# A change to a kernel

A Trainium2 kernel in Tile for eight cores. Each change is traced through the code before it is run; then its result is given, and at the end why.

## The inputs

From the reference program:

~~~python
D_MODEL = 1024
BATCH = 1
SEQ = 512
DEPTH = 2
GRID_W = 64
CTX_LEN = 256
EPS = 1e-6
CONV_DIM = 512
CONV_K = 31
MLSTM_HEADS = 4
MLSTM_DIM = 1024
MLSTM_HEAD_DIM = MLSTM_DIM // MLSTM_HEADS
MLSTM_CHUNK = 64
M_INIT = -1e30
ATTN_HEADS = 8
ATTN_KV_HEADS = 2
ATTN_GROUP = ATTN_HEADS // ATTN_KV_HEADS
ATTN_HEAD_DIM = 64
ATTN_DIM = ATTN_HEADS * ATTN_HEAD_DIM
KV_DIM = ATTN_KV_HEADS * ATTN_HEAD_DIM
Q_BLOCK = 128
ROPE_THETA = 10000.0
D_FF = 2816
FFN_CONV_K = 3
N_BRANCH = 3
IN_SIZES = (2 * CONV_DIM, 3 * MLSTM_DIM, MLSTM_DIM, 4 * MLSTM_HEADS, ATTN_DIM, KV_DIM, KV_DIM, N_BRANCH * D_MODEL)
N_IN = sum(IN_SIZES)
kernel_name = "hybrid_conv_mlstm_gqa_prefix_dit_block"
_drawn_inputs = setup_float32
def setup_float32(seed: int = 0) -> dict:
    key = jax.random.key(0)
    ks = jax.random.split(key, 32)
    f32 = jnp.float32
    D = D_MODEL
    L = DEPTH
    def nrm(i, shape, scale):
        return jax.random.normal(ks[i], shape, f32) * scale
    fb = jnp.linspace(3.0, 6.0, MLSTM_HEADS, dtype=f32)
    zh = jnp.zeros((MLSTM_HEADS,), f32)
    gate_base = jnp.concatenate([zh, fb, zh, fb])
    return {
        "x": nrm(0, (BATCH, SEQ, D), 1.0),
        "c": nrm(1, (BATCH, D), 1.0),
        "ctx": nrm(2, (BATCH, CTX_LEN, D), 1.0),
        "c_ctx": nrm(3, (D,), 1.0),
        "ada_w": nrm(4, (L, D, 6 * D), 0.5 * D ** -0.5),
        "ada_b": nrm(5, (L, 6 * D), 0.02),
        "norm1_w": 1.0 + nrm(6, (L, D), 0.02),
        "norm2_w": 1.0 + nrm(7, (L, D), 0.02),
        "w_in": nrm(8, (L, D, N_IN), D ** -0.5),
        "branch_gate_b": nrm(9, (L, N_BRANCH * D), 0.02),
        "conv_dw_w": nrm(10, (L, CONV_K, CONV_DIM), CONV_K ** -0.5),
        "conv_dw_b": nrm(11, (L, CONV_DIM), 0.02),
        "conv_ln_w": 1.0 + nrm(12, (L, CONV_DIM), 0.02),
        "conv_ln_b": nrm(13, (L, CONV_DIM), 0.02),
        "w_conv_out": nrm(14, (L, CONV_DIM, D), CONV_DIM ** -0.5),
        "mlstm_gate_b": gate_base + nrm(15, (L, 4 * MLSTM_HEADS), 0.1),
        "mlstm_norm_w": 1.0 + nrm(16, (L, MLSTM_DIM), 0.02),
        "w_mlstm_out": nrm(17, (L, MLSTM_DIM, D), MLSTM_DIM ** -0.5),
        "q_norm_w": 1.0 + nrm(18, (L, ATTN_HEAD_DIM), 0.02),
        "k_norm_w": 1.0 + nrm(19, (L, ATTN_HEAD_DIM), 0.02),
        "w_attn_out": nrm(20, (L, ATTN_DIM, D), ATTN_DIM ** -0.5),
        "w_out": nrm(21, (L, D, D), D ** -0.5),
        "ffn_w_up": nrm(22, (L, D, 2 * D_FF), D ** -0.5),
        "ffn_conv_w": nrm(23, (L, FFN_CONV_K, 2 * D_FF), FFN_CONV_K ** -0.5),
        "ffn_conv_b": nrm(24, (L, 2 * D_FF), 0.02),
        "ffn_w_down": nrm(25, (L, D_FF, D), D_FF ** -0.5),
    }
def setup_float32(seed=0):
    import zlib
    import numpy as np
    out = dict(_drawn_inputs(seed))
    spreads = {}
    factors = {'norm1_w': 7.08,
     'norm2_w': 6.32,
     'branch_gate_b': 8.0,
     'conv_dw_b': 8.0,
     'conv_ln_w': 8.0,
     'conv_ln_b': 8.0,
     'mlstm_norm_w': 8.0,
     'q_norm_w': 8.0,
     'k_norm_w': 8.0,
     'ffn_conv_b': 6.809}
    for name, (base, spread) in spreads.items():
        noise = np.random.default_rng([zlib.crc32(name.encode()), seed]).standard_normal(out[name].shape)
        drawn = base * np.exp(spread * noise) if base else spread * noise
        out[name] = jnp.asarray(drawn.astype(out[name].dtype))
    for name, factor in factors.items():
        out[name] = (out[name] * factor).astype(out[name].dtype)
    return out
def setup_inputs():
    return {k: jnp.asarray(v).astype(jnp.bfloat16) for k, v in setup_float32(0).items()}
~~~

## The kernel

This version passes the check below. Parts that the changes do not touch are left out, as marked.

~~~python
import numpy as np
import ml_dtypes
import concourse.bass as bass
from concourse import mybir
BF = mybir.dt.bfloat16
H = mybir.dt.float16
F32 = mybir.dt.float32
ACTF = mybir.ActivationFunctionType
ALU = mybir.AluOpType
AXX = mybir.AxisListType.X
RG = [list(range(8))]
ALL8 = ("core_a", "core_b", "hbm")
EPS = 1e-6
P = 128
# ... lines 15 to 17 left out
R_BGB, R_LNW, R_LNB, R_CDB, R_DW, R_MN = 0, 3, 7, 11, 12, 43
NB = 44
F_W, F_B, NF = 0, 18, 24
C_Q, C_K, C_V, C_AV, C_G, C_AQ, C_AK, C_CA, C_CG, C_MO, C_BG = (
# ... lines 22 to 32 left out
def _constants():
    i = np.arange(P)
    ident = np.eye(P, dtype=np.float32)
# ... lines 36 to 63 left out
def kernel(tc, ins, outs):
    nc = tc.nc
    V, G, T = nc.vector, nc.gpsimd, nc.tensor
# ... lines 67 to 74 left out
    with es:
        es.enter_context(nc.allow_low_precision(reason="16-bit stages feeding 16-bit matmuls"))
        cp = es.enter_context(tc.sbuf_pool(name="const", bufs=1))
        wp = es.enter_context(tc.sbuf_pool(name="weights", bufs=1))
        ap_ = es.enter_context(tc.sbuf_pool(name="acts", bufs=1))
        rp = es.enter_context(tc.sbuf_pool(name="rot", bufs=2))
        psA = es.enter_context(tc.psum_pool(name="psA", bufs=3))
        psB = es.enter_context(tc.psum_pool(name="psB", bufs=2))
        psM = es.enter_context(tc.psum_pool(name="psM", bufs=3))
        def pa(name="pa"):
            return psA.tile([P, 512], F32, name=name, tag="A")
        def pb(name="pb"):
            return psB.tile([P, 512], F32, name=name, tag="B")
        def pm(name="pm"):
            return psM.tile([P, 512], F32, name=name, tag="M")
# ... lines 90 to 94 left out
        def v8(ap, n):
            return ap.rearrange("p (r t) -> p r t", t=n)
        nosync = mybir.DependencyInfo(mybir.DependencyClass.NoSync, mybir.DependencyReason.DATA)
        class Act:
            load, phase = None, []
            def _do(self, i):
                if self.load is not None:
                    tc.add_manual_dep(i.ins, self.load.ins.name, nosync, reason="table order")
                self.phase.append(i)
                return i
            def table(self, name):
                i = nc.scalar.preload_act_table_set(name)
                for j in self.phase:
                    tc.add_manual_dep(i.ins, j.ins.name, nosync, reason="table order")
                self.load, self.phase = i, []
            def activation(self, out, in_, func, **k):
                i = nc.scalar.activation(out, in_, func, **k)
                return self._do(i) if func in (ACTF.Exp, ACTF.Ln, ACTF.Tanh, ACTF.Silu) else i
            def copy(self, *a, **k):
                return nc.scalar.copy(*a, **k)
        S = Act()
        def set_log():
            S.table("natural_log_exp_and_others")
        def set_exp():
            S.table("exp_and_others")
        def set_silu():
            S.table("silu_and_others")
        def after(first, then):
            tc.add_manual_dep(then.ins, first.ins.name,
                              mybir.DependencyInfo(mybir.DependencyClass.Sync, mybir.DependencyReason.DATA),
                              reason="keep weight loads out of the exchange")
        class Queue:
            last = None
            def dma_start(self, **k):
                i = nc.sync.dma_start(**k)
                if self.last is not None:
                    tc.add_manual_dep(i.ins, self.last.ins.name, nosync, reason="load order")
# ... lines 132 to 134 left out
        wib = {}
# ... lines 136 to 175 left out
        def load_win(l):
            t = wp.tile([P, 8, C_MO], BF, name=f"wi{l}", tag="wi")
            wi[l] = t
            def ld(c0, n, off):
                return win_piece(l, t, c0, n, off)
            h = pid // 2
            kv = pid // 4
            first = ld(C_CA, 64, pid * 64)
            ld(C_CG, 64, pid * 64 + 512)
            g = wp.tile([P, 8, 16], BF, name=f"wg{l}", tag="wg")
            wg16[l] = g
            SP.dma_start(out=g[:], in_=ins["w_in"][l][:, 5120:5136].rearrange("(k p) n -> p k n", p=P))
            ld(C_V, 128, pid * 128 + 3072)
            ld(C_AV, 64, kv * 64 + 5776)
            second = ld(C_AQ, 64, pid * 64 + 5136)
            if l == 0:
                SP.dma_start(out=cf[:], in_=d_f32[:, :])
                SP.dma_start(out=cs16[:], in_=d_cs[:, :])
            ld(C_AK, 64, kv * 64 + 5648)
            ld(C_Q, 256, h * 256 + 1024)
            ld(C_K, 256, h * 256 + 2048)
            return first, second
        def load_wib(l):
            t = wp.tile([P, 8, 512], BF, name=f"wib{l}", tag="wib")
# ... lines 200 to 215 left out
        def load_ffn(l):
            wu[l] = wp.tile([P, 8, 704], BF, name=f"wu{l}", tag="wu")
            for h in range(2):
                d = SP.dma_start(out=wu[l][:, :, 352 * h:352 * h + 352],
                                 in_=ins["ffn_w_up"][l][:, bass.ds(pid * 352 + 2816 * h, 352)].rearrange("(k p) n -> p k n", p=P))
            wd[l] = wp.tile([P, 3, 1024], BF, name=f"wd{l}", tag="wd")
            SP.dma_start(out=wd[l][:, 0:2, :],
                         in_=ins["ffn_w_down"][l][bass.ds(pid * 352, 256), :].rearrange("(k p) n -> p k n", p=P))
            SP.dma_start(out=wd[l][0:96, 2, :], in_=ins["ffn_w_down"][l][bass.ds(pid * 352 + 256, 96), :])
            return d
# ... lines 226 to 228 left out
        xn = ap_.tile([96, 1024], BF, name="xn", tag="rs")
        sel = cp.tile([P, 4], F32, name="sel")
        gb16 = cp.tile([P, 2, 16], BF, name="gb16")
        for l in range(2):
            vb[l] = cp.tile([NB, P], BF, name=f"vb{l}")
            V.memset(vb[l][:], 0.0)
            vf[l] = cp.tile([NF, P], BF, name=f"vf{l}")
# ... lines 236 to 238 left out
        nc.scalar.dma_start(out=xn[0:32], in_=ins["ctx"][0])
        nc.scalar.dma_start(out=xn[32:96], in_=ins["x"][0])
# ... lines 241 to 244 left out
        gbf = ins["mlstm_gate_b"].rearrange("l n -> (l n)").unsqueeze(0).broadcast_to([P, 32])
        SP.dma_start(out=gb16[:].rearrange("p l n -> p (l n)"), in_=gbf)
        win0 = load_win(0)
        load_wib(0)
        load_vf(0)
        ident, eye2, rot, bones, ones = (cb[:, 0:128], cb[:, 128:192], cb[:, 192:320], cb[:, 320:448], cb[:, 448:576])
        identf, tri, msk = cf[:, 0:128], (cf[:, 128:256], cf[:, 256:384]), (cf[:, 384:512], cf[:, 512:640])
# ... lines 252 to 264 left out
        car = cp.tile([1, 64], F32, name="car")
        G.memset(car[:], -1e30)
        NU = 416
        ub = cp.tile([P, NU], H, name="ub")
        G.memset(ub[:], 0.0)
        avt = cp.tile([P, 6, 66], H, name="avt")
        G.memset(avt[:], 1.0)
        vv = cp.tile([P, 6, 130], H, name="vv")
        G.memset(vv[:], 1.0)
        identh = cp.tile([P, P], H, name="identh")
        V.tensor_copy(identh[:], ident)
        kta = cp.tile([P, 768], H, name="kta")
        G.memset(kta[:], 1.0)
        qta = cp.tile([P, 768], H, name="qta")
        xt = cp.tile([P, 8, 96], F32, name="xt")
        pst = psA.tile([P, 8, 96], BF, name="pst", tag="A")
        for k in range(8):
            T.transpose(pst[:, k, :], xn[0:96, k * P:(k + 1) * P], ident[0:96, 0:96])
        V.tensor_copy(xt[:], pst[:])
        vta, vt, vtf, wdg, mods, A1, A2, gbs = {}, {}, {}, {}, {}, {}, {}, {}
        def rsqrt_act(out, in_, scale):
            S.activation(out, in_, ACTF.Ln, bias=eps[0:in_.shape[0], :], scale=scale)
            S.activation(out, out, ACTF.Exp, scale=-0.5)
        def prep_va(l, anchor=None):
            n = NA
            ps = psA.tile([P, P], BF, name="psva", tag="A")
            i = T.transpose(ps[:, 0:n], va[l][0:n, :], ident[0:n, 0:n])
            if anchor is not None:
                tc.add_manual_dep(i.ins, anchor.ins.name, nosync, reason="not before")
# ... lines 294 to 304 stand in the diff
            t = cp.tile([P, NB], F32, name=f"vt{l}")
            vt[l] = t
            i = V.tensor_copy(t[:], ps[:, 0:NB])
            if behind is not None:
                tc.add_manual_dep(i.ins, behind.ins.name, nosync, reason="not before")
            V.tensor_scalar(t[:, R_BGB:R_BGB + 3], t[:, R_BGB:R_BGB + 3], 0.5, None, ALU.mult)
            V.tensor_scalar(t[:, R_MN:R_MN + 1], t[:, R_MN:R_MN + 1], 0.5, None, ALU.mult)
            w2 = cp.tile([P, 17, 2], BF, name=f"w2{l}")
            V.memset(w2[:], 0.0)
            for p, q, a, n, tap in ((0, 0, 1, 15, 1), (0, 1, 1, 16, 0), (1, 0, 0, 16, 0), (1, 1, 1, 15, 1)):
                V.tensor_scalar(w2[64 * p:64 * p + 64, a:a + n, q], t[0:64, R_DW + tap:R_DW + tap + 2 * n - 1:2], 0.5, None,
                                ALU.mult)
            wdg[l] = cp.tile([P, 34, 64], BF, name=f"wdg{l}", tag="wdg")
            V.tensor_tensor(wdg[l][:], bcast(eye2, 1, 34), bcast(w2[:].rearrange("p s q -> p (s q)"), 2, 64), ALU.mult)
        def prep_gates(l):
            tmp = rp.tile([P, 8, 4, 4], F32, name="gtmp", tag="w512", bufs=2)
            V.tensor_tensor(tmp[:].rearrange("p k a h -> p (k a) h"),
                            wg16[l][:].rearrange("p k (a h) -> p (k a) h", h=4),
                            bcast(sel[:], 1, 32), ALU.mult)
            V.tensor_reduce(wi[l][:, :, C_G:C_G + 4], tmp[:], AXX, ALU.add)
            tmp2 = rp.tile([P, 4, 4], F32, name="gtmp2")
            V.tensor_tensor(tmp2[:], gb16[:, l].rearrange("p (a h) -> p a h", h=4), bcast(sel[:], 1, 4), ALU.mult)
            gbs[l] = cp.tile([P, 4], F32, name=f"gbs{l}")
            V.tensor_reduce(gbs[l][:], tmp2[:], AXX, ALU.add)
        def exchange(out, in_, stream=None, **kw):
            with tc.collective(replica_groups=RG, shared_outs=[out], sems=1, stream=stream) as cc:
                (recv,) = cc.sems
                inc = cc.remote_dma_broadcast_einops(out, in_, remote_sem=recv, **kw)
                cc.wait_inc(recv, inc, acquire=[out])
        silu = cp.tile([P, 8, 4], H, name="silu")
        def prep_silu():
# ... lines 336 to 338 left out
            S.activation(ce[:], ce[:], ACTF.Exp, scale=-1.0)
            V.tensor_scalar(ce[:], ce[:], 1.0, None, ALU.add)
            V.reciprocal(ce[:], ce[:])
            V.tensor_tensor(ce[:], cT, ce[:], ALU.mult)
            V.tensor_copy(silu[:, :, 0:2], ce[:])
            V.tensor_tensor(silu[:, :, 2:4], ce[:], silu[:, :, 0:2], ALU.subtract)
        def ada(l):
            ps = pa("psada")
            for i in range(6):
                for k in range(8):
                    T.matmul(ps[:, 4 * i:4 * i + 4], wa[l][:, k, i * P:(i + 1) * P], silu[:, k, :],
                             start=(k == 0), stop=(k == 7))
            ms = cp.tile([P, 6, 2], F32, name=f"ms{l}")
            p3 = ps[:, 0:24].rearrange("p (i v) -> p i v", v=4)
            V.tensor_tensor(ms[:], p3[:, :, 2:4], bcast(vta[l][:, A_ADAB:A_ADAB + 6], 2, 2), ALU.add)
            done = V.tensor_tensor(ms[:], ms[:], p3[:, :, 0:2], ALU.add)
            gm = cp.tile([P, 8, 12], F32, name=f"gm{l}")
            exchange(gm[:], ms[:].rearrange("p i v -> p (i v)"), stream="m", repeat="R p f -> S p R f")
            return gm, done
        def prep_mods(l, gm):
            m = gm[:].rearrange("p r w -> p (r w)").rearrange("p (c k v) -> p c k v", c=6, k=8)
            mods[l] = m
            for D, c, r in ((A1, 1, A_N1), (A2, 4, A_N2)):
                D[l] = cp.tile([P, 8, 2], F32, name=f"A{c}{l}")
                V.scalar_tensor_tensor(D[l][:], m[:, c], 1.0, bcast(vta[l][:, r:r + 8], 2, 2), ALU.add, ALU.mult)
        def norm_gather(l, which, t0, late_mod=False):
            Tn = 96 - t0
            A, shc = ((A1, 0), (A2, 3))[which - 1]
            segs = [(0, 32 - t0, Tn)] + ([(1, 0, 32)] if t0 == 0 else [])
            g = ap_.tile([P, 8, 8, Tn], H, name=f"G{which}{l}", tag="g")
            sq = rp.tile([P, 8, 96], BF, name="sq", tag="b96", bufs=3)
            ps = pa("psn")
            for hf in range(2):
                hs = slice(4 * hf, 4 * hf + 4)
                S.activation(sq[:, hs, 0:Tn], xt[:, hs, t0:96], ACTF.Square)
                for k in range(4 * hf, 4 * hf + 4):
                    T.matmul(ps[:, 0:Tn], ones, sq[:, k, 0:Tn], start=(k == 0), stop=(k == 7))
            r = rp.tile([P, 96], F32, name="rn")
            rsqrt_act(r[:, 0:Tn], ps[:, 0:Tn], 1.0 / 1024)
            xa = ap_.tile([P, 8, 96], F32, name=f"xa{which}{l}", tag="rs")
            if late_mod:
                V.tensor_tensor(xa[:], xt[:], bcast(r[:], 1, 8), ALU.mult)
            src = xa[:, :, 0:Tn] if late_mod else xt[:, :, t0:96]
            for v, a, b in segs:
                V.tensor_tensor(xa[:, :, a:b], src[:, :, a:b], bcast(A[l][:, :, v], 2, b - a), ALU.mult)
            if not late_mod:
                V.tensor_tensor(xa[:, :, 0:Tn], xa[:, :, 0:Tn], bcast(r[:, 0:Tn], 1, 8), ALU.mult)
            hs_ = rp.tile([P, 8, Tn], H, name=f"hs{Tn}", tag="b96", bufs=3)
            for v, a, b in segs:
                done = V.tensor_tensor(hs_[:, :, a:b], xa[:, :, a:b], bcast(mods[l][:, shc, :, v], 2, b - a), ALU.add)
            exchange(g[:], hs_[:], repeat="R p k t -> S p R k t")
            return g, done
# ... lines 391 to 393 left out
        gm, done = ada(0)
        after(done, win0[0])
        prep_mods(0, gm)
        g_first, done = norm_gather(0, 1, 0, True)
# ... lines 398 to 407 left out
        def layer(l, g):
            want = l == 0
            t0 = 0 if want else 32
            Tn = 96 - t0
            xs, cs_ = slice(32 - t0, Tn), slice(0, 32 - t0)
            W = wi[l]
# ... lines 414 to 422 left out
            pmm = [None]
            def proj(c0, n, do_c=True, px_=pm, pc_=pm):
                Wt = W
                if c0 >= C_MO:
                    Wt, c0 = wib[l], c0 - C_MO
                px = px_("px")
                for k in range(8):
                    T.matmul(v8(px[0:n, :], 64), Wt[:, k, c0:c0 + n], g[:, :, k, 32:96], start=(k == 0), stop=(k == 7))
                pc = None
                if do_c:
                    pc = pc_("pc")
                    for k in range(8):
                        pmm[0] = T.matmul(v8(pc[0:n, 0:256], 32), Wt[:, k, c0:c0 + n], g[:, :, k, 0:32], start=(k == 0), stop=(k == 7))
                return px, pc
            rx = ap_.tile([P, 8, 6, Tn], H, name=f"rx{l}", tag="q23")
            prep_gates(l)
            set_exp()
            px, pc = proj(C_CA, 128, want)
# ... lines 441 to 469 left out
            for pr in range(3):
                ps = pm("psvg")
                for j in range(2):
                    b = pr * 2 + j
                    for k in range(8):
                        mm = T.matmul(ps[:, 196 * j:196 * j + 196], gl[k][:, b * P:(b + 1) * P], W[:, k, C_V:C_V + 196], start=(k == 0), stop=(k == 7))
# ... lines 476 to 479 left out
            anchors = [mm]
# ... lines 481 to 499 left out
            fc = ap_.tile([P, 2, 6], F32, name=f"fc{l}", tag="fc")
# ... lines 501 to 517 left out
            mr = ap_.tile([64, P], F32, name=f"mr{l}", tag="mr")
            V.tensor_scalar(mr[:], loc[:], cc_[:, 0:1], None, ALU.max)
            mbt = ap_.tile([P, 2, 768], F32, name=f"mb{l}", tag="mb")
            mb = [mbt[:, d, :] for d in range(2)]
# ... lines 522 to 534 left out
            V.tensor_tensor(b[:], p3[:], sinT, ALU.mult)
            V.tensor_tensor(qta[0:64, 256:768], a[0:64], b[0:64], ALU.add)
            V.tensor_tensor(kta[0:64, 256:768], a[64:128], b[64:128], ALU.add)
            V.tensor_copy(qta[0:64, 0:256], ay[1][0:64, 0:256])
            V.tensor_copy(kta[0:64, 0:256], ay[1][64:128, 0:256])
            core = ap_.tile([P, 6144], H, name=f"core{l}", tag="gl")
            snd = core[:, 0:16 * Tn].rearrange("p (r b t) -> p r b t", r=8, b=2)
# ... lines 542 to 544 left out
            ptx = ap_.tile([P, 2, 6, 512], H, name=f"PTx{l}", tag="q01")
            def conv_diag():
                for _, o, n, tt, tn in segs:
                    ps = pm("pcv")
                    m = n // 2
                    for j in range(17):
                        T.matmul(ps[:, 0:m], wdg[l][:, 2 * j:2 * j + 2, :].rearrange("p q c -> p (q c)"),
                                 ub[:, o + j - 8:o + j - 8 + m], start=(j == 0), stop=(j == 16))
                    for q in range(2):
                        S.activation(snd[0:64, :, 0, tt][:, :, q:tn:2], v8(ps[64 * q:64 * q + 64, 0:m], tn // 2), ACTF.Identity,
                                     bias=vt[l][64 * q:64 * q + 64, R_CDB:R_CDB + 1])
                exchange(rx[0:64, :, 0, :], snd[0:64, :, 0, :], stream="c", rearrange="R p S t -> S p R t")
            conv_diag()
            nm = ap_.tile([P, 6], F32, name=f"nm{l}", tag="nm")
            for qb in range(0 if want else 2, 6):
                p1 = pb("s1")
                T.matmul(p1[:, 0:256], qta[0:64, qb * P:(qb + 1) * P], kta[0:64, 0:256], start=True, stop=True)
                V.reduce_max(nm[:, qb:qb + 1], p1[:, 0:256], AXX)
                if qb >= 2:
                    p2 = pb("s2")
                    T.matmul(p2[:], qta[0:64, qb * P:(qb + 1) * P], kta[0:64, 256:768], start=True, stop=True)
                    t = rp.tile([P, 1], F32, name="nm2")
                    V.reduce_max(t[:], p2[:], AXX)
                    V.tensor_tensor(nm[:, qb:qb + 1], nm[:, qb:qb + 1], t[:], ALU.max)
            for lo, nb in ((256, 4), (0, 2)) if want else ((256, 4),):
                pr_ = pb("pnm")
                for j in range(nb):
                    T.transpose(pr_[0:1, j * P:(j + 1) * P], nm[:, lo // P + j:lo // P + j + 1], identf)
                V.tensor_scalar(qta[64:65, lo:lo + nb * P], pr_[0:1, 0:nb * P], -1.0, None, ALU.mult)
            def attention(lo, nb):
                n = nb * P
                kbs = 6 if lo else 2
                pe = []
                for kb in range(kbs):
                    p1 = pb("sT")
                    T.matmul(p1[:, 0:n], kta[0:65, kb * P:(kb + 1) * P], qta[0:65, lo:lo + n], start=True, stop=True)
                    e = (pe_x if lo else pe_c)[:, kb, :]
                    S.activation(e[:, 0:n], p1[:, 0:n], ACTF.Exp)
                    pe.append(e)
                po = pb("po")
                for i in range(nb):
                    for kb in range(kbs):
                        T.matmul(po[:, 65 * i:65 * i + 65], pe[kb][:, i * P:(i + 1) * P], avt[:, kb, 0:65],
                                 start=(kb == 0), stop=(kb == kbs - 1))
                p3 = po[:, 0:65 * nb].rearrange("p (i c) -> p i c", c=65)
                rd = rp.tile([P, 4], F32, name="rd")
                V.reciprocal(rd[:, 0:nb], p3[:, :, 64])
                ao = rp.tile([P, 4, 64], H, name="ao", tag="b512", bufs=6)
                V.tensor_tensor(ao[:, 0:nb, :], p3[:, :, 0:64], bcast(rd[:, 0:nb], 2, 64), ALU.mult)
                pt_ = psB.tile([P, 512], H, name="pat", tag="B")
                for i in range(nb):
                    T.transpose(pt_[0:64, i * P:(i + 1) * P], ao[:, i, :], identh[:])
                tt, tn = (xs, 64) if lo else (cs_, 32)
                S.copy(snd[64:128, :, 0, tt], v8(pt_[0:64, 0:n], tn))
            attention(256, 4)
# ... lines 600 to 632 stand in the diff
                n = nq * P
                q0 = lo // P
                for sb in range(q0 + nq):
                    i = sb - q0
                    for d in range(2):
                        bias = aa[:, d, sb:sb + 1]
                        o = PT[lo](d, sb)
                        if i < 0:
                            S.activation(o[:, 0:n], mb[d][:, lo:lo + n], ACTF.Exp, scale=-1.0, bias=bias)
                            continue
                        dg = rp.tile([P, P], F32, name="dg", tag="dg", bufs=4)
                        V.scalar_tensor_tensor(dg[:], mb[d][:, lo + i * P:lo + (i + 1) * P], bias, msk[d], ALU.subtract, ALU.max)
                        S.activation(o[:, i * P:(i + 1) * P], dg[:], ACTF.Exp, scale=-1.0)
# ... lines 646 to 698 stand in the diff
            V.tensor_scalar(mu[:, 0:Tn], ps[:, 0:Tn], 1.0 / 512, None, ALU.mult)
            xc = rp.tile([P, 4, 96], F32, name="xc", tag="t96", bufs=4)
            for j in range(2):
# ... lines 702 to 708 stand in the diff
            rsqrt_act(rl[:, 0:Tn], ps[:, 0:Tn], 1.0 / 512)
            V.tensor_tensor(xc[:, :, 0:Tn], xc[:, :, 0:Tn], bcast(rl[:, 0:Tn], 1, 4), ALU.mult)
            V.tensor_tensor(xc[:, :, 0:Tn], xc[:, :, 0:Tn], bcast(vt[l][:, R_LNW:R_LNW + 4], 2, Tn), ALU.mult)
            V.tensor_tensor(xc[:, :, 0:Tn], xc[:, :, 0:Tn], bcast(vt[l][:, R_LNB:R_LNB + 4], 2, Tn), ALU.add)
            zc = rp.tile([P, 4, 96], F32, name="zc", tag="t96", bufs=4)
            V.tensor_scalar(zc[:, :, 0:Tn], xc[:, :, 0:Tn], -40.0, None, ALU.max)
            S.activation(zc[:, :, 0:Tn], zc[:, :, 0:Tn], ACTF.Exp, scale=-1.0)
            S.activation(zc[:, :, 0:Tn], zc[:, :, 0:Tn], ACTF.Ln, bias=1.0)
# ... lines 717 to 742 stand in the diff
            def branch(pool, w, k0, nk, src, half):
                ps = pool("br")
                for j in range(4):
                    c0 = (half * 4 + j) * P
                    for r in range(nk):
                        T.matmul(ps[:, j * Tn:(j + 1) * Tn], w[:, k0 + r, c0:c0 + P], src[:, r, 0:Tn],
                                 start=(r == 0), stop=(r == nk - 1))
                return ps
            def gated(ps, half, i):
                t = rp.tile([P, 4, 96], F32, name=f"mt{i}", tag="t96", bufs=4)
                V.tensor_tensor(t[:, :, 0:Tn], ps[:, 0:4 * Tn].rearrange("p (j t) -> p j t", j=4),
                                rx[:, half * 4:half * 4 + 4, 3 + i, :], ALU.mult)
                return t
            bra = [branch(pb, wca[l], 0, 4, at, half) for half in range(2)]
            brc = [branch(pm, wca[l], 4, 4, yc, half) for half in range(2)]
            hm = rx[:, :, 1, :].bitcast(BF)
            sq = rp.tile([P, 8, 96], BF, name="sqm", tag="b96", bufs=3)
            V.tensor_tensor(sq[:, :, 0:Tn], hm, hm, ALU.mult)
            y = ap_.tile([P, 8, 96], F32, name=f"ym{l}", tag="rs")
            V.tensor_tensor(y[:, :, 0:Tn], hm, rx[:, :, 2, :], ALU.mult)
            ps = pa("psm")
            for r in range(8):
                T.matmul(ps[:, (r // 2) * Tn:(r // 2 + 1) * Tn], ones, sq[:, r, 0:Tn], start=(r % 2 == 0), stop=(r % 2 == 1))
            rm = rp.tile([P, 4, 96], F32, name="rm", tag="t96", bufs=4)
            rsqrt_act(rm[:, :, 0:Tn], ps[:, 0:4 * Tn].rearrange("p (h t) -> p h t", h=4), 1.0 / 256)
            ymb = rp.tile([P, 8, 96], H, name="ymb", tag="b96", bufs=3)
            y4 = y[:].rearrange("p (h j) t -> p h j t", j=2)
            m4 = ymb[:].rearrange("p (h j) t -> p h j t", j=2)
            for j in range(2):
                V.tensor_tensor(m4[:, :, j, 0:Tn], y4[:, :, j, 0:Tn], rm[:, :, 0:Tn], ALU.mult)
            mg = rp.tile([P, 8, 96], H, name="mg", tag="b96", bufs=3)
            brm = [branch(pa, wml[l], 0, 8, ymb, half) for half in range(2)]
            part = []
            for half in range(2):
                ta, tb_ = gated(bra[half], half, 2), gated(brc[half], half, 0)
                V.tensor_tensor(ta[:, :, 0:Tn], ta[:, :, 0:Tn], tb_[:, :, 0:Tn], ALU.add)
                part.append(ta)
            for half in range(2):
                tm = gated(brm[half], half, 1)
                V.tensor_tensor(mg[:, half * 4:half * 4 + 4, 0:Tn], tm[:, :, 0:Tn], part[half][:, :, 0:Tn], ALU.add)
            def residual(ps, half, c):
                p4 = ps[:, 0:4 * Tn].rearrange("p (j t) -> p j t", j=4)
                hs = slice(half * 4, half * 4 + 4)
                t = rp.tile([P, 4, 96], F32, name="rst", tag="t96", bufs=4)
                for v, s in ((0, xs), (1, cs_)):
                    if s.stop > s.start:
                        V.tensor_tensor(t[:, :, s], p4[:, :, s], bcast(mods[l][:, c, hs, v], 2, s.stop - s.start), ALU.mult)
# ... lines 790 to 799 stand in the diff
            act = [act01[:, 0, :], act01[:, 1, :], act2[:, 0, :]]
            fsegs = [(256, 512, xs, 64)] + ([(0, 256, cs_, 32)] if want else [])
            gated_load = want
            for i in range(3):
                n = P if i < 2 else 96
                if i != 1:
                    full = ap_.tile([P, 2, 768], F32, name=f"fy{i}{l}", tag="mb")
                    bufs = {256: [full[:, h_, 256:768] for h_ in range(2)], 0: [full[:, h_, 0:256] for h_ in range(2)]}
                else:
                    half_ = ap_.tile([P, 768], F32, name=f"fyc{l}", tag="rs")
                    bufs = {256: [rp.tile([P, 512], F32, name=f"fyx{hh}", tag="w512", bufs=2) for hh in range(2)],
                            0: [half_[:, 0:256], half_[:, 256:512]]}
                for lo, w, tt, tn in fsegs:
                    ys = []
                    for hh in range(2):
                        ps = pa("psu")
                        for k in range(8):
                            c0 = hh * 352 + i * P
                            got = T.matmul(v8(ps[0:n, 0:w], tn), wu[l][:, k, c0:c0 + n], g2[:, :, k, tt], start=(k == 0), stop=(k == 7))
                            if gated_load:
                                after(got, load_wib(1))
                                load_wca(1)
                                load_wml(1)
                                gated_load = False
                        y = bufs[lo][hh]
                        cw = F_W + (hh * 3 + i) * 3
                        S.activation(y[0:n, 0:w], ps[0:n, 0:w], ACTF.Identity, scale=vtf[l][0:n, cw + 1:cw + 2],
                                     bias=vtf[l][0:n, F_B + hh * 3 + i:F_B + hh * 3 + i + 1])
                        V.scalar_tensor_tensor(y[0:n, 1:w], ps[0:n, 0:w - 1], vtf[l][0:n, cw:cw + 1], y[0:n, 1:w],
                                               ALU.mult, ALU.add)
                        V.scalar_tensor_tensor(y[0:n, 0:w - 1], ps[0:n, 1:w], vtf[l][0:n, cw + 2:cw + 3], y[0:n, 0:w - 1],
                                               ALU.mult, ALU.add)
                        ys.append(y)
                    S.activation(ys[1][0:n, 0:w], ys[1][0:n, 0:w], ACTF.Silu)
                    V.tensor_tensor(act[i][0:n, lo:lo + w], ys[0][0:n, 0:w], ys[1][0:n, 0:w], ALU.mult)
            snd2 = ap_.tile([P, 2, 8, 4, Tn], BF, name=f"snd2{l}", tag="q01")
            rx2 = ap_.tile([P, 2, 8, 4, Tn], BF, name=f"rx2{l}", tag="q23")
            for p in range(2):
                for j in range(4):
                    c0 = (p * 4 + j) * P
                    for lo, w, tt, tn in fsegs:
                        ps = (pm, pb)[j % 2]("psd")
                        for i in range(3):
                            n = P if i < 2 else 96
                            T.matmul(ps[:, 0:w], wd[l][0:n, i, c0:c0 + P], act[i][0:n, lo:lo + w], start=(i == 0), stop=(i == 2))
                        if lo:
                            S.copy(snd2[:, p, :, j, xs], v8(ps[:, 0:w], 64))
                        else:
                            V.tensor_copy(snd2[:, p, :, j, cs_], v8(ps[:, 0:w], 32))
                exchange(rx2[:, p], snd2[:, p], stream="ca"[p], rearrange="R p S b t -> S p R b t")
            set_log()
            if not want:
                os_ = ap_.tile([64, 2, 512], BF, name="os", tag="rs")
                og = wp.tile([64, 2, 8, 512], BF, name="og", tag="X0")
            for p in range(2):
                ps = pa("pss")
                for r in range(8):
                    T.matmul(ps[:, 0:4 * Tn], ident, rx2[:, p, r].rearrange("p b t -> p (b t)"), start=(r == 0), stop=(r == 7))
                residual(ps, p, 5)
                if not want:
                    ps = pb("pso2")
                    for j in range(4):
                        T.transpose(ps[0:64, j * P:(j + 1) * P], xt[:, p * 4 + j, 32:96], identf)
                    V.tensor_copy(os_[:, p, :], ps[0:64, :])
                    exchange(og[:, p], os_[:, p, :], stream="gh"[p], repeat="R p f -> S p R f")
# ... lines 865 to 867 left out
~~~

## The check

Each version is built for the chip and then run in the instruction-level simulator with its race detector on. The run must end, and the outputs must be finite and agree with the reference within bounds. A version can fail by a data race, a semaphore race, a deadlock, NaN or inf, wrong values, a read of memory that it has not written, or a refusal by the build. The simulator fills memory that was never written with NaN and refuses most reads of bytes that still belong to an earlier tile. Tile gives a tile its slot at its first write; tiles of one tag take their slots in the order in which the code first writes them, while other ready work may be reordered; a deadlock over slots is found when the kernel is built.

## Change 1, to the kernel above

~~~diff
--- before.py
+++ after.py
@@ -294,11 +294,12 @@
             vta[l] = cp.tile([P, NA], F32, name=f"vta{l}")
             V.tensor_copy(vta[l][:, 0:n], ps[:, 0:n])
             V.tensor_scalar(vta[l][0:64, A_QK:A_QK + 1], vta[l][0:64, A_QK:A_QK + 1], 0.125, None, ALU.mult)
-        def prep_vf(l):
+        def prep_vf(l, behind):
             ps = psA.tile([P, P], BF, name="psvf", tag="A")
             T.transpose(ps[:, 0:NF], vf[l][:], ident[0:NF, 0:NF])
             vtf[l] = cp.tile([P, NF], F32, name=f"vtf{l}")
-            V.tensor_copy(vtf[l][:], ps[:, 0:NF])
+            i = V.tensor_copy(vtf[l][:], ps[:, 0:NF])
+            tc.add_manual_dep(i.ins, behind.ins.name, nosync, reason="not before")
         def prep_vb(l, behind=None):
             ps = psA.tile([P, P], BF, name="psvb", tag="A")
             T.transpose(ps[:, 0:NB], vb[l][:], ident[0:NB, 0:NB])
@@ -600,33 +601,6 @@
             if want:
                 attention(0, 2)
             exchange(rx[64:128, :, 0, :], snd[64:128, :, 0, :], stream="a", rearrange="R p S t -> S p R t")
-            qt = ap_.tile([P, 2, 768], H, name=f"qt{l}", tag="qt")
-            kt = ap_.tile([P, 2, 768], H, name=f"kt{l}", tag="kt")
-            def project_q(j):
-                px, pc = proj(C_Q + 128 * j, 128, want)
-                S.copy(qt[:, j, 256:768], px[:])
-                if want:
-                    S.copy(qt[:, j, 0:256], pc[:, 0:256])
-            def project_k(j):
-                px, pc = proj(C_K + 128 * j, 128)
-                anchors.append(pmm[0])
-                (S.copy if j == 0 else V.tensor_copy)(kt[:, j, 256:768], px[:])
-                S.copy(kt[:, j, 0:256], pc[:, 0:256])
-            project_q(0)
-            project_q(1)
-            project_k(0)
-            psm = pa("psmt")
-            T.transpose(psm[:, 0:64], mr[:], identf[0:64, 0:64])
-            emc = ap_.tile([P, 2, 6], F32, name=f"emc{l}", tag="emc")
-            V.tensor_tensor(emc[:], psm[:, 0:64].rearrange("p (d w) -> p d w", d=2)[:, :, 0:6], fc[:], ALU.add)
-            V.tensor_scalar(emc[:], emc[:], -80.0, None, ALU.max)
-            S.activation(emc[:], emc[:], ACTF.Exp, scale=-1.0)
-            project_k(1)
-            if want:
-                prep_va(1, anchors[-1])
-                gm1 = ada(1)[0]
-                load_ffn(0)
-                load_win(1)
             PT = {}
             def weights(lo, nq, tile_):
                 PT[lo] = lambda d, sb: tile_[:, d, sb]
@@ -646,53 +620,26 @@
                         oa, ob = ((i + 1) * P, n) if d == 0 else (0, i * P)
                         if ob > oa:
                             S.activation(o[:, oa:ob], mb[d][:, lo + oa:lo + ob], ACTF.Exp, scale=-1.0, bias=bias)
-            def scores(lo, nq):
-                n = nq * P
-                q0 = lo // P
-                for sb in range(q0 + nq):
-                    p1 = pa("ms")
-                    for j in range(2):
-                        T.matmul(p1[:, 0:n], kt[:, j, sb * P:(sb + 1) * P], qt[:, j, lo:lo + n], start=(j == 0), stop=(j == 1))
-                    i = sb - q0
-                    for d in range(2):
-                        a, b = (0, n) if i < 0 else ((i * P, n) if d == 0 else (0, (i + 1) * P))
-                        o = PT[lo](d, sb)[:, a:b]
-                        V.tensor_tensor(o, p1[:, a:b], o, ALU.mult)
-            reads = []
-            def readout(lo, nq):
-                q0 = lo // P
-                pt_ = psB.tile([P, 512], BF, name="pht", tag="B")
-                for i in range(nq):
-                    tb = q0 + i
-                    ps = pa("num")
-                    for d in range(2):
-                        if d == 0:
-                            sbs = list(range(tb + 1))
-                        elif lo:
-                            sbs = [0, 1] + list(range(tb, 6))
-                        else:
-                            sbs = list(range(tb, 2))
-                        for sb in sbs:
-                            mm = T.matmul(ps[:, 129 * d:129 * d + 129], PT[lo](d, sb)[:, i * P:(i + 1) * P], vv[:, sb, 0:129],
-                                     start=(sb == sbs[0]), stop=(sb == sbs[-1]))
-                    dn = rp.tile([P, 2], F32, name="dnm", bufs=4)
-                    V.scalar_tensor_tensor(dn[:], ps[:, 128:258:129], -1.0, emc[:, :, tb], ALU.mult, ALU.max)
-                    V.tensor_tensor(dn[:], dn[:], ps[:, 128:258:129], ALU.max)
-                    V.reciprocal(dn[:], dn[:])
-                    h0 = rp.tile([P, P], F32, name="h0", tag="dg", bufs=4)
-                    S.activation(h0[:], ps[:, 0:128], ACTF.Copy, scale=dn[:, 0:1])
-                    h1 = rp.tile([P, P], BF, name="h1", bufs=2)
-                    V.scalar_tensor_tensor(h1[:], ps[:, 129:257], dn[:, 1:2], h0[:], ALU.mult, ALU.add)
-                    T.transpose(pt_[:, i * P:(i + 1) * P], h1[:], ident)
-                reads.append(mm)
-                tt, tn = (xs, 64) if lo else (cs_, 32)
-                V.tensor_copy(snd[:, :, 1, tt].bitcast(BF), v8(pt_[:, 0:nq * P], tn))
             weights(256, 4, ptx[:])
             if want:
                 weights(0, 2, pt_c)
-            sndg = ap_.tile([P, 8, 4, Tn], H, name=f"sndg{l}", tag="mb")
-            scores(256, 4)
-            ps = pm("psl")
+            qt = ap_.tile([P, 2, 768], H, name=f"qt{l}", tag="qt")
+            kt = ap_.tile([P, 2, 768], H, name=f"kt{l}", tag="kt")
+            def project_q(j):
+                px, pc = proj(C_Q + 128 * j, 128, want)
+                S.copy(qt[:, j, 256:768], px[:])
+                if want:
+                    S.copy(qt[:, j, 0:256], pc[:, 0:256])
+            def project_k(j):
+                px, pc = proj(C_K + 128 * j, 128)
+                anchors.append(pmm[0])
+                (S.copy if j == 0 else V.tensor_copy)(kt[:, j, 256:768], px[:])
+                S.copy(kt[:, j, 0:256], pc[:, 0:256])
+            project_q(0)
+            project_q(1)
+            project_k(0)
+            project_k(1)
+            ps = pa("psl")
             for r in range(8):
                 T.matmul(ps[:, 0:Tn], ones[0:64, :], rx[0:64, r, 0, :], start=(r == 0), stop=(r == 7))
             mu = rp.tile([P, 96], F32, name="mu")
@@ -702,7 +649,7 @@
                 V.tensor_tensor(xc[64 * j:64 * j + 64, :, 0:Tn], rx[0:64, j:8:2, 0, :], bcast(mu[0:64, 0:Tn], 1, 4), ALU.subtract)
             sq = rp.tile([P, 4, 96], BF, name="sqc", tag="b96", bufs=3)
             S.activation(sq[:, :, 0:Tn], xc[:, :, 0:Tn], ACTF.Square)
-            ps = pm("psl2")
+            ps = pa("psl2")
             for r in range(4):
                 T.matmul(ps[:, 0:Tn], ones, sq[:, r, 0:Tn], start=(r == 0), stop=(r == 3))
             rl = rp.tile([P, 96], F32, name="rl")
@@ -717,26 +664,136 @@
             S.activation(zc[:, :, 0:Tn], zc[:, :, 0:Tn], ACTF.Exp, scale=-1.0)
             yc = rp.tile([P, 4, 96], H, name="yc", tag="yc", bufs=1)
             V.tensor_tensor(yc[:, :, 0:Tn], xc[:, :, 0:Tn], zc[:, :, 0:Tn], ALU.mult)
+            set_exp()
+            psm = pa("psmt")
+            T.transpose(psm[:, 0:64], mr[:], identf[0:64, 0:64])
+            emc = ap_.tile([P, 2, 6], F32, name=f"emc{l}", tag="emc")
+            V.tensor_tensor(emc[:], psm[:, 0:64].rearrange("p (d w) -> p d w", d=2)[:, :, 0:6], fc[:], ALU.add)
+            V.tensor_scalar(emc[:], emc[:], -80.0, None, ALU.max)
+            S.activation(emc[:], emc[:], ACTF.Exp, scale=-1.0)
             if want:
-                scores(0, 2)
-                readout(0, 2)
-            readout(256, 4)
-            exchange(rx[:, :, 1, :], snd[:, :, 1, :], stream="h", rearrange="R p S t -> S p R t")
-            set_exp()
+                prep_va(1, anchors[-1])
+                gm1 = ada(1)[0]
+                load_ffn(0)
+                load_win(1)
+            class Order:
+                last = None
+                def __call__(self, fn, *a, **k):
+                    i = fn(*a, **k)
+                    if self.last is not None:
+                        tc.add_manual_dep(i.ins, self.last.ins.name, nosync, reason="matmul order")
+                    self.last = i
+                    return i
+            po_ = Order()
+            def score(lo, nq, sb):
+                n = nq * P
+                q0 = lo // P
+                p1 = pa("ms")
+                for j in range(2):
+                    po_(T.matmul, p1[:, 0:n], kt[:, j, sb * P:(sb + 1) * P], qt[:, j, lo:lo + n], start=(j == 0), stop=(j == 1))
+                i = sb - q0
+                for d in range(2):
+                    a, b = (0, n) if i < 0 else ((i * P, n) if d == 0 else (0, (i + 1) * P))
+                    o = PT[lo](d, sb)[:, a:b]
+                    V.tensor_tensor(o, p1[:, a:b], o, ALU.mult)
+            hb = {}
+            def read(tb):
+                lo = 0 if tb < 2 else 256
+                i = tb - lo // P
+                ps = pa("num")
+                for d in range(2):
+                    if d == 0:
+                        sbs = list(range(tb + 1))
+                    elif lo:
+                        sbs = [0, 1] + list(range(tb, 6))
+                    else:
+                        sbs = list(range(tb, 2))
+                    for sb in sbs:
+                        po_(T.matmul, ps[:, 129 * d:129 * d + 129], PT[lo](d, sb)[:, i * P:(i + 1) * P], vv[:, sb, 0:129],
+                            start=(sb == sbs[0]), stop=(sb == sbs[-1]))
+                dn = rp.tile([P, 2], F32, name="dnm", bufs=4)
+                V.scalar_tensor_tensor(dn[:], ps[:, 128:258:129], -1.0, emc[:, :, tb], ALU.mult, ALU.max)
+                V.tensor_tensor(dn[:], dn[:], ps[:, 128:258:129], ALU.max)
+                V.reciprocal(dn[:], dn[:])
+                h0 = rp.tile([P, P], F32, name="h0", tag="dg", bufs=4)
+                S.activation(h0[:], ps[:, 0:128], ACTF.Copy, scale=dn[:, 0:1])
+                hb[tb] = rp.tile([P, P], BF, name="h1", bufs=4)
+                V.scalar_tensor_tensor(hb[tb][:], ps[:, 129:257], dn[:, 1:2], h0[:], ALU.mult, ALU.add)
+            hp = {}
+            def turn(*tbs):
+                for tb in tbs:
+                    lo = 0 if tb < 2 else 256
+                    if lo not in hp:
+                        hp[lo] = psB.tile([P, 512], BF, name="pht", tag="B")
+                    i = tb - lo // P
+                    po_(T.transpose, hp[lo][:, i * P:(i + 1) * P], hb[tb][:], ident)
+                if tb in (1, 5):
+                    tt, tn = (xs, 64) if lo else (cs_, 32)
+                    V.tensor_copy(snd[:, :, 1, tt].bitcast(BF), v8(hp[lo][:, 0:8 * tn], tn))
+            def gate(i, part):
+                bias = 0.0 if i == 0 else vt[l][:, R_BGB + i - 1:R_BGB + i]
+                w = vt[l][:, R_MN:R_MN + 1] if i == 0 else 0.5
+                lo, n, tt, tn = ((32, 512, xs, 64), (0, 256, cs_, 32))[part]
+                ps = pm("pg")
+                for k in range(8):
+                    po_(T.matmul, v8(ps[:, 0:n], tn), wib[l][:, k, 128 * i:128 * i + 128], g[:, :, k, lo:lo + tn],
+                        start=(k == 0), stop=(k == 7))
+                o = sndg[:, :, i, tt]
+                S.activation(o, v8(ps[:, 0:n], tn), ACTF.Tanh, scale=0.5, bias=bias)
+                V.tensor_scalar(o, o, w, w, ALU.mult, ALU.add)
+            def send_h():
+                exchange(rx[:, :, 1, :], snd[:, :, 1, :], stream="h", rearrange="R p S t -> S p R t")
+            def send_mo():
+                exchange(rx[:, :, 2, :], sndg[:, :, 0, :], stream="c", rearrange="R p S t -> S p R t")
+            sndg = ap_.tile([P, 8, 4, Tn], H, name=f"sndg{l}", tag="mb")
+            for sb in range(3):
+                score(256, 4, sb)
+            if want:
+                gate(0, 0)
+                score(256, 4, 3)
+                gate(0, 1)
+                score(256, 4, 4)
+                gate(1, 0)
+                score(256, 4, 5)
+                score(0, 2, 0)
+                score(0, 2, 1)
+                gate(1, 1)
+                read(2)
+                read(3)
+                read(4)
+                gate(2, 0)
+                turn(2, 3)
+                read(5)
+                read(0)
+                read(1)
+                turn(4)
+                gate(2, 1)
+                turn(5, 0, 1)
+                send_h()
+                send_mo()
+                gate(3, 0)
+                gate(3, 1)
+            else:
+                gate(0, 0)
+                score(256, 4, 3)
+                score(256, 4, 4)
+                gate(1, 0)
+                score(256, 4, 5)
+                gate(2, 0)
+                read(2)
+                read(3)
+                read(4)
+                turn(2)
+                read(5)
+                turn(3, 4)
+                gate(3, 0)
+                turn(5)
+                send_h()
+                send_mo()
+            exchange(rx[:, :, 3:6, :], sndg[:, :, 1:4, :], stream="g", rearrange="R p S b t -> S p R b t")
             at = rp.tile([P, 4, 96], H, name="at", tag="b96", bufs=3)
             for j in range(2):
                 V.tensor_copy(at[64 * j:64 * j + 64, :, 0:Tn], rx[64:128, j:8:2, 0, :])
-            for i in range(4):
-                px, pc = proj(C_MO + 128 * i, 128, want, pm, pm)
-                bias = 0.0 if i == 0 else vt[l][:, R_BGB + i - 1:R_BGB + i]
-                S.activation(sndg[:, :, i, xs], v8(px[:], 64), ACTF.Tanh, scale=0.5, bias=bias)
-                if want:
-                    S.activation(sndg[:, :, i, cs_], v8(pc[:, 0:256], 32), ACTF.Tanh, scale=0.5, bias=bias)
-                w = vt[l][:, R_MN:R_MN + 1] if i == 0 else 0.5
-                V.tensor_scalar(sndg[:, :, i, :], sndg[:, :, i, :], w, w, ALU.mult, ALU.add)
-                if i == 0:
-                    exchange(rx[:, :, 2, :], sndg[:, :, 0, :], stream="c", rearrange="R p S t -> S p R t")
-            exchange(rx[:, :, 3:6, :], sndg[:, :, 1:4, :], stream="g", rearrange="R p S b t -> S p R b t")
             set_log()
             if want:
                 prep_mods(1, gm1)
@@ -790,10 +847,10 @@
                 V.tensor_tensor(xt[:, hs, t0:96], xt[:, hs, t0:96], t[:, :, 0:Tn], ALU.add)
             for half in range(2):
                 residual(branch(pa, wo[l], 0, 8, mg, half), half, 2)
-            g2, _ = norm_gather(l, 2, t0)
-            prep_vf(l)
+            g2, done = norm_gather(l, 2, t0)
+            prep_vf(l, done)
             if want:
-                prep_vb(1)
+                prep_vb(1, done)
             set_silu()
             act01 = ap_.tile([P, 2, 768], BF, name=f"act01{l}", tag="qt")
             act2 = ap_.tile([P, 1, 768], BF, name=f"act2{l}", tag="kt")
~~~

### Trace

1. The diff, hunk by hunk.
   - `prep_vf(l, behind)`: adds a NoSync edge on the DVE copy out of the psA tile `psvf`.
   - Hunk at 600: `qt`, `kt`, `project_q/k`, `emc`, `prep_va(1)`, `ada(1)`, `load_ffn(0)` and `load_win(1)` leave their early place.
   - Hunk at 646: `scores` and `readout` go. `weights` now runs before the q/k projections. `psl` moves from tag "M" to tag "A".
   - Hunk at 702: `psl2` moves from tag "M" to tag "A".
   - Hunk at 717: `set_exp` moves up, and the `emc` block and layer-1 preparation land after it. New helpers are `Order`, `score`, `read`, `turn`, `gate`, `send_h`, `send_mo`, with an interleaved schedule per layer. Among the tags touched are "A", "B", "M", "dg", "h1" (4 slots), "mb", "qt", "kt".
   - Hunk at 790: `done` goes to `prep_vf` and to `prep_vb(1, done)`.

2. `prep_vf` and `prep_vb`. `norm_gather` returns `g, done`, where `done` is the last DVE add into `hs_`. That add stands earlier in the code than the copies and needs nothing from them, so the edge cannot close a cycle. The psA tiles `psvf` and `psvb` hold two of three slots until `done`. `norm_gather`'s own `psn` is traced earlier and takes its slot first. Closed.

3. Weights and "mb". `sndg` shares the one "mb" slot with `mbt`, and its first write is the Tanh in `gate(0, 0)`. Could that overwrite values still needed? All reads of `mb[d]` are in `weights(256, 4, …)` and `weights(0, 2, …)`, which are now both traced earlier, and the release of `mbt` depends on them. Closed. `gate(i, part)` covers i = 0..3 with part 0 (xs, 512 columns), and with part 1 (cs_, 256 columns) when `want`. For layer 0 the calls are (0,0),(0,1),(1,0),(1,1),(2,0),(2,1),(3,0),(3,1): complete. For layer 1, (0..3, 0) fills Tn = 64. Each slice of `sndg` that an exchange sends is written in full before that exchange.

4. Weights of the gates. `wib[l][:, k, 128*i:128*i+128]` reaches column 512 of a 512-column tile, which agrees with `proj`, where `c0 - C_MO` is subtracted. The moving slice `g[:, :, k, 32:96]` matches `xs` for layer 0. For layer 1 the slice is also 32:96 as in `proj`. `load_win(1)` reuses tag "wi", and all matmuls on `W` for q and k are traced before it, so its release waits for them. Closed.

5. `score`. The products overwrite `PT` in place: for layer 0 sb 0..5 at lo = 256 and sb 0..1 at lo = 0. All of sb 0..5 precede `read(2)`; both of `score(0, 2, ·)` precede `read(0)`. `kt` and `qt` are written by copies earlier. Closed.

6. Slots of "h1" and "A" against the chain `po_`. Layer 0 order: read 2, 3, 4, turn(2, 3), read 5, 0, 1, turn(4), turn(5, 0, 1). `hb[2..5]` take slots 0..3; `hb[0]` takes slot 0 again and `hb[1]` slot 1. Does the chained PE order block this? The transposes of 2 and 3 stand earlier in the chain than the matmuls of read(0) and read(1), so slots 0 and 1 come free. In layer 1 only four are made. Each "A" tile is emptied by DVE or ACT work that needs no later PE instruction. No cycle.

7. "B" in layer 0. `hp[256]` is first written in `turn(2, 3)` and `hp[0]` in `turn(5, 0, 1)`: two live tiles and two slots. Both come after the attention tiles, whose releases need nothing from this chain. Closed as to space.

8. Who copies those banks into `snd`? The body of `turn` is
   `for tb in tbs:` … `po_(T.transpose, hp[lo][:, i * P:(i + 1) * P], hb[tb][:], ident)`, and then, at the indentation of the `for`, `if tb in (1, 5):` with `V.tensor_copy(snd[:, :, 1, tt].bitcast(BF), v8(hp[lo][:, 0:8 * tn], tn))`.
   The test therefore runs once a call, with the last `tb` and last `lo`.
   Layer 1: `turn(2)` ends at 2, no copy; `turn(3, 4)` ends at 4, no copy; `turn(5)` ends at 5, lo = 256, copies 512 columns to xs. Right.
   Layer 0: `turn(2, 3)` ends at 3, no copy; `turn(4)` no copy; `turn(5, 0, 1)` runs 5 (lo 256), 0 (lo 0), 1 (lo 0) and tests tb = 1. The copy taken is `hp[0][:, 0:256]` into `snd[:, :, 1, cs_]`, columns 0:32. `hp[256]` is filled by four transposes and never read.

9. Does anything else fill `snd[:, :, 1, 32:96]` in layer 0? `conv_diag` writes `snd[0:64, :, 0, tt]` and `attention` writes `snd[64:128, :, 0, tt]`: index 0 only. The removed `readout(256, 4)` was the printed writer of index 1 at xs. Lines 542 to 544, next to the view, are left out; no printed line gives them such a write. `send_h` then runs `exchange(rx[:, :, 1, :], snd[:, :, 1, :], …)` over all 96 columns, on every core.

10. What do those bytes hold? `snd` is columns 0:1536 of `core`, tag "gl", bufs 1. The printed `gl[k]` operand of the `psvg` matmuls suggests an earlier tile of that tag. `core` never wrote the xs columns of index 1, so the exchange reads bytes that are either an earlier tile's or never written. This is certain on every schedule, because no instruction that could write them exists.

11. Remaining places. `set_exp` stands before `emc`'s Exp and the Tanh gates; the Trainium skill lists exp and tanh together in `exp_and_others`, so the gates find their function. `send_mo` reads `sndg[:, :, 0, :]`, complete after gates (0,0) and (0,1). No second fault appears.

12. Forecast. The space, slot and order questions close. The missing evacuation of `hp[256]` in layer 0 does not: the "h" exchange sends 64 of 96 columns that `core` never wrote. The checker should refuse the read itself, before any value could be compared.

Verdict before the run: it reads memory that it has not written, or goes out of bounds (chance of passing: 4 in 100).

### Result

The version read memory that it had not written, or went out of bounds.

~~~text
concourse.bass_interp.WorkerFailure: Worker process crashed during simulation: 2 (exit code 1), 4 (exit code 1), 5 (exit code 1), 6 (exit code 1), 7 (exit code 1), 8 (exit code 1)
Worker 2 raised RuntimeError: Attempt to read data for sbuf tensor core0_588 (id: 80) accessed memory that's potentially conflicting with
- gl0_370 (line 415, id: 55)
(The other workers' errors are in this exception's `raised`, and on stderr.)
~~~

## Trying a fix

Steps 8 to 10 found this. Worker 2's message is the "h" exchange reading `core0_588` on xs bytes of index 1 that layer 0 never wrote, so they still belong to `gl0_370`, the earlier tile of tag "gl". Each finished `hp[lo]` needs its copy, so the `if` belongs inside the loop over `tbs`.

~~~diff
--- before.py
+++ after.py
@@ -728,7 +728,7 @@
                     i = tb - lo // P
                     po_(T.transpose, hp[lo][:, i * P:(i + 1) * P], hb[tb][:], ident)
-                if tb in (1, 5):
-                    tt, tn = (xs, 64) if lo else (cs_, 32)
-                    V.tensor_copy(snd[:, :, 1, tt].bitcast(BF), v8(hp[lo][:, 0:8 * tn], tn))
+                    if tb in (1, 5):
+                        tt, tn = (xs, 64) if lo else (cs_, 32)
+                        V.tensor_copy(snd[:, :, 1, tt].bitcast(BF), v8(hp[lo][:, 0:8 * tn], tn))
             def gate(i, part):
                 bias = 0.0 if i == 0 else vt[l][:, R_BGB + i - 1:R_BGB + i]
~~~

In layer 0, `turn(5, 0, 1)` now copies 512 columns to xs after block 5 and 256 columns to cs_ after block 1, so all 96 columns are written before `send_h`. Layer 1 still copies once, at block 5. Tag "B" holds two tiles in two slots, and the added copy waits only for earlier transposes. The remaining risk is a fault in the reordered schedule or in left-out lines that the first stop hid; it looks small. Chance of passing: 86 in 100.

The patched version passed the check.

The pass confirms that the missing copy was the whole of the fault the check met: the schedule and the exchanges after it also held in the simulator (the patched version was not run on a chip). The patch cures the fault. It adds one copy in layer 0, leaves layer 1 as it was, and gives up no part of the change. `turn` is the one place that needed mending.

## Why change 1 failed

The rule that decides the case comes from the check: most reads of bytes that still belong to an earlier tile are refused, and the "h" exchange's read was one of them. Before the change, `readout` ended with the copy into `snd`, and it was called once for each `lo`, so each bank had its own copy whatever the order of the blocks.

By the code, a chip would send stale bytes as layer 0's mLSTM result for the 64 columns of `xs` and give wrong values (not run).

The trace in hindsight. The forecast was right, by the right cause. Step 8 decided it by running `turn(5, 0, 1)` by hand; steps 9 and 10 followed the 64 unwritten columns to the exchange. Step 9 rested in part on the left-out lines next to the `snd` view, and step 10 only suggested an earlier tile of tag "gl". The message settles the second, and the patched version, which adds only the missing copy and passed, bears out the first. Step 7's two live "B" tiles and step 6's "h1" slots stand unchanged in the patched version, and that it built bears them out.

To carry over. Where per-block code is folded into a helper that loops over its arguments, run each call with several arguments by hand and check that an `if` on the loop variable is tested for every block it must serve.
